# A change to a kernel

A Trainium2 kernel in raw Bass. Each change is traced through the code before it is run; then its result is given, and at the end why.

## The inputs

From the reference program:

~~~python
D_MODEL = 1024
BATCH = 1
SEQ = 1024
DEPTH = 2
CTX_LEN = 256
GRID_W = 64
N_MIXERS = 2
N_HEADS = 16
N_KV_HEADS = 4
HEAD_DIM = D_MODEL // N_HEADS
GROUP = N_HEADS // N_KV_HEADS
Q_WIDTH = N_HEADS * HEAD_DIM
KV_WIDTH = N_KV_HEADS * HEAD_DIM
WINDOW = 128
Q_BLOCK = 128
ROPE_BASE = 10000.0
AXIS_ROT = HEAD_DIM // 2
F_GROUPS = 4
N_EXPERTS = 64
TOP_K = 8
N_EXPERT_GROUPS = 8
TOPK_GROUPS = 4
EXPERT_FF = D_MODEL // 4
SHARED_FF = D_MODEL // 4
ROUTED_SCALE = 2.5
MOE_BLOCK = 128
N_ATTN_LAYERS = (DEPTH + N_MIXERS - 1) // N_MIXERS
N_FNET_LAYERS = DEPTH // N_MIXERS
DEEPNORM_ALPHA = (2.0 * DEPTH) ** 0.25
DEEPNORM_BETA = (8.0 * DEPTH) ** -0.25
LN_EPS = 1e-5
MOD_EPS = 1e-6
kernel_name = "hybrid_swa_fnet_moe_diffusion_trunk"
_drawn_inputs = setup_inputs
def setup_inputs(seed: int = 0) -> dict:
    key = jax.random.key(seed)
    ks = jax.random.split(key, 20)
    f32 = jnp.float32
    D = D_MODEL
    def nrm(k, shape, s):
        return jax.random.normal(k, shape, f32) * s
    qkv_col_scale = jnp.concatenate([jnp.ones((Q_WIDTH + KV_WIDTH,), f32),
                                     jnp.full((KV_WIDTH,), DEEPNORM_BETA, f32)])
    return {
        "x": nrm(ks[0], (BATCH, SEQ, D), 1.0),
        "c": nrm(ks[1], (BATCH, D), 1.0),
        "ctx": nrm(ks[2], (BATCH, CTX_LEN, D), 1.0),
        "c_ctx": nrm(ks[3], (D,), 1.0),
        "w_ada": nrm(ks[4], (DEPTH, D, 6 * D), D ** -0.5),
        "b_ada": nrm(ks[5], (DEPTH, 6 * D), 0.02),
        "ln_g": 1.0 + nrm(ks[6], (DEPTH, 2, D), 0.02),
        "ln_b": nrm(ks[7], (DEPTH, 2, D), 0.02),
        "attn_w_qkv": nrm(ks[8], (N_ATTN_LAYERS, D, Q_WIDTH + 2 * KV_WIDTH), D ** -0.5) * qkv_col_scale,
        "attn_w_o": nrm(ks[9], (N_ATTN_LAYERS, Q_WIDTH, D), Q_WIDTH ** -0.5 * DEEPNORM_BETA),
        "attn_sinks": nrm(ks[10], (N_ATTN_LAYERS, N_HEADS), 0.5),
        "fnet_w": nrm(ks[11], (N_FNET_LAYERS, D, D), D ** -0.5 * DEEPNORM_BETA),
        "router_w": nrm(ks[12], (DEPTH, D, N_EXPERTS), D ** -0.5),
        "router_bias": nrm(ks[13], (DEPTH, N_EXPERTS), 0.01),
        "exp_w_gate": nrm(ks[14], (DEPTH, N_EXPERTS, D, EXPERT_FF), D ** -0.5),
        "exp_w_up": nrm(ks[15], (DEPTH, N_EXPERTS, D, EXPERT_FF), D ** -0.5),
        "exp_w_down": nrm(ks[16], (DEPTH, N_EXPERTS, EXPERT_FF, D), EXPERT_FF ** -0.5 * DEEPNORM_BETA),
        "sh_w_gate": nrm(ks[17], (DEPTH, D, SHARED_FF), D ** -0.5),
        "sh_w_up": nrm(ks[18], (DEPTH, D, SHARED_FF), D ** -0.5),
        "sh_w_down": nrm(ks[19], (DEPTH, SHARED_FF, D), SHARED_FF ** -0.5 * DEEPNORM_BETA),
    }
def setup_inputs(seed=0):
    import zlib
    import numpy as np
    out = dict(_drawn_inputs(seed))
    spreads = {}
    factors = {'attn_sinks': 8.0}
    for name, (base, spread) in spreads.items():
        noise = np.random.default_rng([zlib.crc32(name.encode()), seed]).standard_normal(out[name].shape)
        drawn = base * np.exp(spread * noise) if base else spread * noise
        out[name] = __import__('jax').numpy.asarray(drawn.astype(out[name].dtype))
    for name, factor in factors.items():
        out[name] = (out[name] * factor).astype(out[name].dtype)
    return out
~~~

## The kernel

This version passes the check below. Parts that the changes do not touch are left out, as marked.

~~~python
from contextlib import ExitStack
import numpy as np
import concourse.bass as bass
from concourse import mybir
F32 = mybir.dt.float32
BF16 = mybir.dt.bfloat16
I32 = mybir.dt.int32
U32 = mybir.dt.uint32
ALU = mybir.AluOpType
ACT = mybir.ActivationFunctionType
AX = mybir.AxisListType.X
ds = bass.ds
# ... lines 13 to 19 left out
HEADS, KV_HEADS, HD = 16, 4, 64
# ... lines 21 to 75 left out
def at_least(eng, sem, value):
    if not isinstance(value, int) or value > 0:
        eng.wait_ge(sem, value)
# ... lines 79 to 112 left out
    before = np.where(p[:, None] <= p[None, :], 0, gone)
    after = np.where(p[None, :] <= p[:, None], 0, gone)
# ... lines 115 to 156 left out
def trunk(nc, A, out):
# ... lines 158 to 164 left out
    with ExitStack() as whole:
# ... lines 166 to 233 left out
        def project_qkv(kT, v, modc, mask, sink):
# ... lines 235 to 240 left out
            with ExitStack() as ctx:
# ... lines 242 to 279 left out
                own, mod_own, rope_own = sem("ada_own"), sem("mod_own"), sem("rope_own")
# ... lines 281 to 298 left out
                with nc.Block(no_gpsimd_drain=True) as block:
# ... lines 300 to 362 left out
                    def _(dve):
                        link = Links(dve, own)
# ... lines 365 to 412 left out
                        def add_slices(s, half):
                            for n in range(begin[s, half], begin[s, half] + bursts[s, half]):
                                l, q, k, h = place(n)
                                dve.wait_ge(later_in[n % len(later)], 16 * (n // len(later) + 1))
                                at_least(dve, acc_done, n - 1)
# ... lines 418 to 460 left out
                    def _(act):
# ... lines 462 to 472 left out
                        for s in range(N + 2):
# ... lines 474 to 488 left out
                            if CT <= s - 2 < N:
                                t = s - 2 - CT
                                act.wait_ge(T_done, s - 1)
                                at_least(act, q_out, t * 16)
# ... lines 493 to 496 left out
                    def _(pe):
# ... lines 498 to 518 left out
                        def whole_rows(g):
# ... lines 520 to 522 left out
                            at_least(pe, sum_done, g)
# ... lines 524 to 566 left out
                            if s >= N:
                                whole_rows(2 * (s - N) + 1)
        def attend(kT, v, w_o, oT, first_q, mask, sink):
            W = 3 * P
            S = W + CTX
            SC = HD ** -0.5
            H, KC, PAIRS = HEADS, S // P, HEADS // 2
            N = NT * PAIRS
            with ExitStack() as ctx:
                sb, ps, sem = pools(ctx)
                qT = first_q[:].rearrange("p (i k c) -> p i k c", i=2, k=KT)
                identb = sb("identb", [P, P], BF16)
                nsink = sb("nsink", [P, H])
                mx, nm = sb("mx", [P, 2, 2]), sb("nm", [P, H])
                rs, es, den = sb("row_sum", [P, H]), sb("sink_exp", [P, H // 2]), sb("den", [P, H // 2])
                share = sb("share", [P, 4, P])
                spread = sb("den_spread", [P, 4, 2, HD])
                prob = sb("prob", [P, 2, 2, S])
                pT = sb("pT", [P, 2, 4, S])
                zero = logits[:].rearrange("p t e -> p (t e)")
                pair = [ps(f"pair{i}", [P, 1536]) for i in range(2)]
                psO, psR = ps("att_o", [P, 4, P]), ps("att_den", [P, 4, P])
                set_up, own = sem("att_set_up"), sem("att_own")
                q_in = [sem(f"q_in{i}") for i in range(2)]
                w_in, zeroed, zero_out = sem("w_o_in"), sem("zero_rows_done"), sem("zero_rows_out")
                far_mm, score_mm, max_done, exp_done = sem("far_mm"), sem("score_mm"), sem("max_done"), sem("exp_done")
                T_first, T_rest, copied_a, copied_d, pv_mm, o_done = (sem(n) for n in (
                    "probT_first", "probT_rest", "probT_a", "probT_d", "pv_mm", "o_done"))
                sink_in, sink_done, den_own, den_done, spread_done, den_mm, share_done = (sem(n) for n in (
                    "sink_in", "sink_done", "den_own", "den_done", "den_spread_done", "den_mm", "share_done"))
                def heads(p):
                    t, j = divmod(p, PAIRS)
                    c, half, a = j // 4, j // 2 % 2, j % 2
                    return t, (2 * c + a) * 4 + 2 * half
                def near_tiles(t):
                    return range(max(0, t - 1), min(NT, t + 2))
                def width(p):
                    near = len(near_tiles(p // PAIRS)) * P
                    return near, near + CTX
                def slot(t, j):
                    near = near_tiles(t)
                    return near[j] + 1 if j < len(near) else NT + 2 + j - len(near)
                def halves_of(p, buf):
                    s = width(p)[1]
                    return [buf[:, j * s:(j + 1) * s] for j in range(2)]
                with nc.Block(no_gpsimd_drain=True) as block:
                    @block.sync
                    def _(sp):
                        def load(t):
                            sp.dma_start(qT[:, t % 2].rearrange("p k c -> p (k c)"), q_dram[t]).then_inc(q_in[t % 2], 16)
                        sp.wait_ge(q_out, 16 * NT)
                        for a in range(2):
                            for c in range(2):
                                first = (2 * c + a) * 4 * HD
                                sp.dma_start(w_o[a * HD:(a + 1) * HD, 4 * c:4 * c + 4],
                                             A["attn_w_o"][0, first:first + 4 * HD].rearrange("(i p) n -> p i n", p=HD)).then_inc(w_in, 16)
                        sp.wait_ge(zeroed, 1)
                        sp.dma_start(u_dram[DUMMY:, :].rearrange("p (h c) -> p h c", h=2),
                                     zero.unsqueeze(1).to_broadcast([P, 2, D // 2])).then_inc(zero_out, 16)
                        for l in range(DEPTH):
                            half = y_dram[l].rearrange("(n p j) (h c) -> j h p n c", p=P, j=2, h=2)
                            for h in range(2):
                                sp.dma_start(half[1, h], zero.unsqueeze(1).to_broadcast([P, YROWS // P, D // 2])).then_inc(zero_out, 16)
                                sp.dma_start(half[0, h, :, NT], zero).then_inc(zero_out, 16)
                        for t in range(2, NT):
                            sp.wait_ge(score_mm, PAIRS * (t - 1))
                            load(t)
                        sp.wait_ge(w_in, 64)
                        sp.wait_ge(zero_out, 16 + 64 * DEPTH)
                    @block.gpsimd
                    def _(pool):
                        pool.memset(zero, 0.0).then_inc(zeroed, 1)
                        pool.wait_ge(zeroed, 1)
                        for n in range(2 * NT):
                            pool.wait_ge(den_done, n + 1)
                            at_least(pool, den_mm, n)
                            pool.tensor_copy(spread[:], den[:].rearrange("p (a i) -> p i a", a=2).unsqueeze(3).to_broadcast([P, 4, 2, HD])
                                             ).then_inc(spread_done, 1)
                    @block.vector
                    def _(dve):
# ... lines 647 to 658 stand in the diff
                            dve.scalar_tensor_tensor(out=nm[:, h:h + 2], in0=mx[:, p % 2], scalar=-SC, in1=nsink[:, h:h + 2],
                                                     op0=ALU.mult, op1=ALU.min).then_inc(max_done, 1)
                        def copy(p):
                            q = p // 2
                            dve.wait_ge(T_first, p + 1)
                            at_least(dve, pv_mm, 2 * q - 2)
                            two = pT[:, q % 2, p % 2 * 2:p % 2 * 2 + 2].rearrange("p s c -> p (s c)")
                            dve.tensor_copy(two[:, 0:512], pair[p % 2][:, 0:512]).then_inc(copied_d, 1)
                        def sinks(n):
                            c = n % 2
                            dve.wait_ge(max_done, 4 * n + 4)
                            at_least(dve, den_done, n)
                            dve.tensor_tensor(es[:], sink[:, 8 * c:8 * c + 8], nm[:, 8 * c:8 * c + 8], ALU.add).then_inc(sink_in, 1)
                        def denominators(n):
                            c = n % 2
                            dve.wait_ge(sink_done, n + 1)
                            dve.wait_ge(exp_done, 8 * n + 8)
                            at_least(dve, spread_done, n)
                            dve.tensor_tensor(es[:], rs[:, 8 * c:8 * c + 8], es[:], ALU.add).then_inc(den_own, 1)
                            dve.wait_ge(den_own, n + 1)
                            dve.reciprocal(den[:], es[:]).then_inc(den_done, 1)
                        def divide(n):
                            t, c = n // 2, n % 2
# ... lines 682 to 700 stand in the diff
                            t, h = heads(p)
                            act.wait_ge(max_done, p + 1)
                            at_least(act, T_rest, p - 1)
                            if p % 4 == 0:
                                at_least(act, den_done, p // 4 - 1)
                            for j in range(2):
                                act.activation(prob[:, p % 2, j, 0:width(p)[1]], halves_of(p, pair[p % 2])[j], ACT.Exp, scale=SC,
                                               bias=nm[:, h + j:h + j + 1], accum_out=rs[:, h + j:h + j + 1]).then_inc(exp_done, 1)
                        def copy(p):
                            q = p // 2
                            act.wait_ge(T_rest, p + 1)
                            at_least(act, pv_mm, 2 * q - 2)
                            two = pT[:, q % 2, p % 2 * 2:p % 2 * 2 + 2].rearrange("p s c -> p (s c)")
                            act.activation(two[:, 512:2 * width(p)[1]], pair[p % 2][:, 512:2 * width(p)[1]], ACT.Copy).then_inc(copied_a, 1)
                        def sinks(n):
                            act.wait_ge(sink_in, n + 1)
                            act.activation(es[:], es[:], ACT.Exp).then_inc(sink_done, 1)
                        def shares(n):
                            act.wait_ge(den_mm, n + 1)
                            at_least(act, o_done, n)
                            act.activation(share[:], psR[:], ACT.Copy).then_inc(share_done, 1)
                        exps(0)
                        for p in range(N):
                            copy(p)
                            if p % 4 == 2:
                                sinks(p // 4)
                            if p >= 4 and p % 4 == 0:
                                shares(p // 4 - 1)
                            if p + 1 < N:
                                exps(p + 1)
                        shares(N // 4 - 1)
                    @block.tensor
                    def _(pe):
                        pe.wait_ge(set_up, 1)
                        def scores(p):
                            t, h = heads(p)
                            kv, k = h // 4, h // 2
                            if p % PAIRS == 0:
                                at_least(pe, q_in[t % 2], t // 2 * 16)
                            at_least(pe, copied_a, p - 1)
                            at_least(pe, copied_d, p - 1)
                            sc, tiles, (W, S) = halves_of(p, pair[p % 2]), near_tiles(t), width(p)
                            q = [qT[j * HD:(j + 1) * HD, t % 2, k] for j in range(2)]
                            near = [kT[j * HD:(j + 1) * HD, kv, slot(t, 0) * P:slot(t, 0) * P + W] for j in range(2)]
                            far = [kT[j * HD:(j + 1) * HD, kv, (NT + 2) * P:(NT + 2) * P + CTX] for j in range(2)]
                            if len(tiles) < 3:
                                for j in range(2):
                                    last = pe.matmul(sc[j][:, W:S], q[j], far[j], start=True, stop=True)
                                last.then_inc(far_mm, 1)
                                for j in range(2):
                                    pe.matmul(sc[j][:, 0:W], q[j], near[j], start=True, stop=False)
                            else:
                                pe.matmul(sc[0][:, W + P:S], q[0], far[0][:, P:CTX], start=True, stop=True).then_inc(far_mm, 1)
                                pe.matmul(sc[1][:, W:S], q[1], far[1], start=True, stop=True)
                                pe.matmul(sc[0][:, W:W + P], q[0], far[0][:, 0:P], start=True, stop=True)
                                pe.wait_ge(far_mm, p + 1)
                                for j in (1, 0):
                                    pe.matmul(sc[j][:, 0:W], q[j], near[j], start=True, stop=False)
                            edge = [i for i, k in enumerate(tiles) if k != t]
                            for j in range(2):
                                over = sc[j][:, 0:W].rearrange("p (s c) -> p s c", c=P)[:, edge[0]:edge[-1] + 1:2]
                                last = pe.matmul(over, identb[:], mask[:, tiles[edge[0]] - t + 1:tiles[edge[-1]] - t + 2:2], start=False, stop=True)
                            last.then_inc(score_mm, 1)
                        def turn(p):
                            S = width(p)[1]
                            for j in range(2):
                                pe.wait_ge(exp_done, 2 * p + j + 1)
                                for k in range(S // P):
                                    if j == 0 and k == 512 // P:
                                        last.then_inc(T_first, 1)
                                        pe.wait_ge(exp_done, 2 * p + 2)
                                    last = pe.transpose(halves_of(p, pair[p % 2])[j][:, k * P:(k + 1) * P], prob[:, p % 2, j, k * P:(k + 1) * P], ident[:])
                                if S == 512 and j == 0:
                                    last.then_inc(T_first, 1)
                            last.then_inc(T_rest, 1)
                        def values(q, some):
                            t, qd = divmod(q, 4)
                            c, half = divmod(qd, 2)
                            if some[0] == 0:
                                pe.wait_ge(copied_a, 2 * q + 2)
                                pe.wait_ge(copied_d, 2 * q + 2)
                                if half == 0:
                                    at_least(pe, o_done, 2 * t + c)
                            S = width(2 * q)[1]
                            for j in some:
                                if j >= S // P:
                                    continue
                                for a in range(2):
                                    kv = 2 * c + a
# ... lines 790 to 793 left out
                        def denominators(n):
                            pe.wait_ge(spread_done, n + 1)
                            at_least(pe, share_done, n)
# ... lines 797 to 810 left out
        def mix(layer, src, w, logits, place, moving, ids, skey, slots, small,
                hot, pad, idx, xg, own_sems, first_mm, yo_out, load_in, load_down, expert):
            with ExitStack() as ctx:
# ... lines 814 to 864 left out
                own, hown, rown = sem("mix_own"), sem("sh_own"), sem("route_own")
# ... lines 866 to 876 left out
                with nc.Block(no_gpsimd_drain=True) as block:
# ... lines 878 to 917 left out
                    def _(dve):
                        tt, ts = dve.tensor_tensor, dve.tensor_scalar
                        def norms(t):
                            link = Links(dve, own, t * 9)
# ... lines 922 to 926 left out
                            at_least(dve, u_out[t % 2], t // 2 * 16)
# ... lines 928 to 930 left out
                        def turn_blocks(t):
                            dve.wait_ge(u_done, t + 1)
                            at_least(dve, uT_done, t)
# ... lines 934 to 996 left out
                        link(dve.tensor_reduce(tot, wt, AX, ALU.add))
# ... lines 998 to 1006 left out
                        link(dve.tensor_reduce(keycol, kd, AX, ALU.add))
                        link(ts(gt, key, keycol, None, ALU.is_gt))
                        link(dve.tensor_reduce(rank, gt, AX, ALU.add))
# ... lines 1010 to 1033 left out
                        dve.tensor_reduce(pad[:, 0:1], psG[:, 0, 0:2], AX, ALU.add)
# ... lines 1035 to 1042 left out
                    def _(act):
# ... lines 1044 to 1066 left out
                        def store(t):
                            act.wait_ge(d_mm, t + 1)
                            at_least(act, yo_out[t % 2], t // 2 * 16)
# ... lines 1070 to 1106 left out
                    def _(pe):
                        def mixed(t):
                            if t >= 1:
                                pe.wait_ge(own, 9 * (t - 1) + 1)
# ... lines 1111 to 1120 left out
                        def turn_h(t):
                            pe.wait_ge(h_done, t + 1)
                            at_least(pe, l_done, t + DEEP - 1 if t < NT - DEEP - 1 else t + DEEP if t < NT - DEEP else NT)
# ... lines 1124 to 1131 left out
                        def score(t, turned_h):
                            pe.wait_ge(uT_done, t + 1)
                            at_least(pe, l_done, t)
                            at_least(pe, hT_done, turned_h)
# ... lines 1136 to 1201 left out
        def experts(layer, place, moving, ids, skey, ring, slots, small, w_in, wd_in, load_in, load_down, expert, spent,
# ... lines 1203 to 1208 left out
            with ExitStack() as ctx:
# ... lines 1210 to 1258 left out
                with nc.Block(no_gpsimd_drain=True) as block:
# ... lines 1260 to 1294 left out
                    def _(pool):
# ... lines 1296 to 1306 left out
                        def add(b, par):
                            pool.wait_ge(y_done, b + 1)
                            pool.wait_ge(out_idx, b + 1)
                            at_least(pool, added, b * 16)
# ... lines 1311 to 1330 left out
                    def _(dve):
# ... lines 1332 to 1343 left out
                        def indices(b, par, lag):
# ... lines 1345 to 1348 left out
                            dve.tensor_reduce(w_all[:, ds(b, 1)], pick[:, 3:6], AX, ALU.add)
                            dve.tensor_reduce(pad[:, 0:1], pick[:, 0:2], AX, ALU.add)
# ... lines 1351 to 1361 left out
                        def turn_blocks(b, par):
                            dve.wait_ge(gathered[par], 16 * (b // 2 + 1))
                            at_least(dve, moved, b - HAND)
# ... lines 1365 to 1395 left out
                        def weigh(b, par, before):
                            dve.wait_ge(d_mm, b + 2)
                            at_least(dve, added, before)
                            dve.scalar_tensor_tensor(out=yo[:, par], in0=psD[:].rearrange("p a b -> p (a b)"), scalar=w_all[:, ds(b, 1)], in1=gate2,
                                                     op0=ALU.mult, op1=ALU.mult).then_inc(y_done, 1)
                        def targets(b, par, before):
                            at_least(dve, added, before)
# ... lines 1403 to 1405 left out
                        def overflow():
# ... lines 1407 to 1415 left out
                            link(dve.tensor_reduce(nblk[:], cmp8, AX, ALU.add))
# ... lines 1417 to 1420 left out
                            link(dve.tensor_reduce(rb[:], le[:], AX, ALU.add))
                            link(dve.tensor_reduce(kb[:], lep[:], AX, ALU.max))
# ... lines 1423 to 1425 left out
                            link(dve.tensor_reduce(capb[:], lep[:], AX, ALU.add))
                            link(tt(lep[:], sel[:], idf[:], ALU.mult))
                            link(dve.tensor_reduce(rowf[:, 2:3], lep[:], AX, ALU.add))
# ... lines 1429 to 1631 left out
        def finish(layer):
            SLOTS, Z = 3, 3
            with ExitStack() as ctx:
# ... lines 1635 to 1646 left out
                with nc.Block(no_gpsimd_drain=True) as block:
# ... lines 1648 to 1672 left out
                    def _(dve):
                        halved = ident[:].rearrange("p (r j) -> p r j", j=2)
                        dve.tensor_tensor(pairs[:], halved[:, :, 0], halved[:, :, 1], ALU.add).then_inc(paired, 1)
                        def joined(t):
                            dve.wait_ge(y_mm, t + 1)
                            at_least(dve, x_done, t - Z + 1)
# ... lines 1679 to 1685 left out
                        def scaled(t):
                            dve.wait_ge(z_mid, t + 1)
                            dve.wait_ge(ready, t + 1)
                            at_least(dve, x_out[t % 2], t // 2 * 16)
# ... lines 1690 to 1701 left out
                    def _(act):
                        for t in range(NT):
                            at, zt = slice(t, t + 1), z[:, t % Z]
                            act.wait_ge(z_done, t + 1)
                            at_least(act, sq_done, t - 1)
# ... lines 1707 to 1723 left out
        def fourier(layer, fT, w_f):
# ... lines 1725 to 1730 left out
            with ExitStack() as ctx:
# ... lines 1732 to 1757 left out
                paired, y_mm, ln_in, own, x_done = (sem(n) for n in ("paired", "y_summed", "ln_in", "fin_own", "x_done"))
# ... lines 1759 to 1766 left out
                with nc.Block(no_gpsimd_drain=True) as block:
# ... lines 1768 to 1825 left out
                    def _(dve):
# ... lines 1827 to 1831 left out
                        def fold(k):
                            j, m = divmod(k, 2)
                            dve.wait_ge(u_made, 2 * j + 2)
                            at_least(dve, T_mm, k - 1)
                            tt(pm[:, m], u[:, 2 * j % 3], u[:, (2 * j + 1) % 3], ALU.subtract if m else ALU.add).then_inc(folded, 1)
                        for i, t in enumerate(TURN):
                            link = Links(dve, own, i * 4)
# ... lines 1839 to 1872 left out
                    def _(act):
# ... lines 1874 to 1914 left out
                        def turned(k):
                            act.wait_ge(T_mm, k + 1)
                            at_least(act, feat_mm, 2 * (k - 1))
# ... lines 1918 to 1950 left out
                        for g in range(FG):
                            act.wait_ge(B_mm, g + 1)
                            at_least(act, used, g - 1)
# ... lines 1954 to 1956 left out
                    def _(pe):
                        def total(i):
                            pe.wait_ge(y_in[i % 3], 16 * (i // 3 + 1))
                            if i >= 1:
                                pe.wait_ge(own, 4 * (i - 1) + 1)
# ... lines 1962 to 1984 left out
                        def turn(k):
                            pe.wait_ge(folded, k + 1)
                            at_least(pe, uT_done, k)
# ... lines 1988 to 1990 left out
                        def features(k):
# ... lines 1992 to 1994 left out
                            for c in range(2):
                                at_least(pe, F_done, 2 * (k - 1) + c + 1)
# ... lines 1997 to 2029 left out
                        for g in range(FG):
                            s, at = 3 * (g % 2), g * FGW
                            at_least(pe, used, g - 1)
# ... lines 2033 to 2116 left out
~~~

## The check

Each version is built for the chip and then run in the instruction-level simulator with its race detector on. The run must end, and the outputs must be finite and agree with the reference within bounds. A version can fail by a data race, a semaphore race, a deadlock, NaN or inf, wrong values, a read of memory that it has not written, or a refusal by the build. The simulator fills memory that was never written with NaN and refuses most reads of bytes that still belong to an earlier tile. The race detector takes semaphore waits and drains, with what follows from them, as order. Queue order serves between TensorE's matmuls and transposes, except in the row-tile case below; on another engine it does not order a compute instruction's write after an earlier compute instruction's read, whatever the distance. It also counts as data races, when nothing orders them, two engines on one PSUM bank and 32-partition quadrant, reads included; two matmuls from different row tiles of one tiling mode into one bank and quadrant; and two Pool instructions in which different Q7 cores both read or both write the same 16 partitions, the cores being counted from each operand's start partition. A wait on an engine's compute instruction covers its earlier compute instructions. Most reads of SBUF or PSUM bytes last written under another tensor's name are refused, padding included.

## Change 1, to the kernel above

~~~diff
--- before.py
+++ after.py
@@ -647,12 +647,13 @@
                         dve.tensor_copy(identb[:], ident[:]).then_inc(set_up, 1)
                         dve.tensor_scalar(nsink[:], sink[:], -1.0, None, ALU.mult).then_inc(set_up, 1)
                         dve.wait_ge(set_up, 2)
-                        def top(p):
-                            t, h = heads(p)
+                        def largest(p, j):
                             dve.wait_ge(score_mm, p + 1)
                             at_least(dve, max_done, p - 1)
-                            dve.tensor_reduce(mx[:, p % 2], pair[p % 2][:, 0:2 * width(p)[1]].rearrange("p (a s) -> p a s", a=2), AX, ALU.max).then_inc(own, 1)
-                            dve.wait_ge(own, p + 1)
+                            dve.tensor_reduce(mx[:, p % 2, j:j + 1], halves_of(p, pair[p % 2])[j], AX, ALU.max).then_inc(own, 1)
+                        def shift(p):
+                            t, h = heads(p)
+                            dve.wait_ge(own, 2 * p + 2)
                             if p % 4 == 0:
                                 at_least(dve, sink_in, p // 4 - 1)
                                 at_least(dve, exp_done, 2 * (p - 4))
@@ -682,19 +683,23 @@
                             dve.wait_ge(share_done, n + 1)
                             dve.wait_ge(pv_mm, 4 * n + 4)
                             dve.tensor_tensor(oT[:, 4 * c:4 * c + 4, t * P:(t + 1) * P], psO[:], share[:], ALU.mult).then_inc(o_done, 1)
-                        top(0)
-                        top(1)
+                        largest(0, 0)
+                        largest(0, 1)
+                        shift(0)
                         for p in range(N + 2):
+                            if p + 1 < N:
+                                largest(p + 1, 0)
                             if p < N:
                                 copy(p)
+                            if p + 1 < N:
+                                largest(p + 1, 1)
+                                shift(p + 1)
                             if p % 4 == 2 and p < N:
                                 sinks(p // 4)
                             if p % 4 == 3 and p < N:
                                 denominators(p // 4)
                             if p >= 5 and p % 4 == 1:
                                 divide(p // 4 - 1)
-                            if p + 2 < N:
-                                top(p + 2)
                     @block.scalar
                     def _(act):
                         def exps(p):
~~~

### Trace

1. Hunks, in order.
 - Hunk 1 replaces `top(p)` by `largest(p, j)` and `shift(p)`. `largest` reduces one half of `pair[p % 2]` into `mx[:, p % 2, j:j + 1]` and adds 1 to `own`. `shift` keeps `nm` and `max_done`, and its wait on `own` becomes `2 * p + 2`.
 - Hunk 2 replaces the opening `top(0)`, `top(1)` by both halves of pair 0 and `shift(0)`. In trip p, `largest(p + 1, 0)` stands before `copy(p)`, and `largest(p + 1, 1)` and `shift(p + 1)` stand after it. `top(p + 2)` at the trip's end goes.

2. Operands. `mx` is `[P, 2, 2]`, so `mx[:, p % 2, j:j + 1]` is `[P, 1]`. The input `halves_of(p, pair[p % 2])[j]` is `[P, S]`, with S = 512 for edge tiles (t = 0 or 7) and 640 otherwise. Reducing along X gives one value per partition, which matches. The old view split `0:2*S` as a = 2, so half j was columns j·S to (j+1)·S; the new slices are the same columns. The source is one fp32 tensor in PSUM and the output is in SBUF, which the Vector engine may do: the Trainium skill's PSUM page limits it to at most one PSUM tensor input per instruction. Half 1 at S = 640 covers columns 640 to 1279, banks 1 and 2; the old read also crossed banks. `shift` reads `mx[:, p % 2]`, two columns, both written by then.

3. Count of `own`. Each p adds 2, in order 0,0 then 1,1 and so on.
 - `shift(0)` waits 2 after two increments.
 - `shift(1)`, trip 0, waits 4: `largest(1,0)` and `largest(1,1)` make 4.
 - `shift(63)`, trip 62, waits 128 after 128 increments.
 The increments precede the wait on the same queue, and all printed increments of this semaphore are the Vector engine's, so no other increment can meet the value. Some PE lines (790-793, 797-810) are not printed; no printed line outside this function waits on `own`. The wait is needed, since the Trainium skill's Vector page says the pipeline drain does not make a same-engine read-after-write safe; it covers both halves.

4. Could `mx` be overwritten while `shift(p - 2)` still reads it? `at_least(dve, max_done, p - 1)` stands in every `largest`. For p = 2 it waits 1, which is `shift(0)`; for p = 33 it waits 32, which is `shift(31)`. Those shifts are issued earlier: `shift(0)` before the loop, `shift(31)` in trip 30, while `largest(33, 0)` is in trip 32. Write after read is ordered by a semaphore, not by the queue, and the wait can always be met.

5. Could `nm` be overwritten too early? Its sixteen columns recur every 8 pairs. For p = 8, `shift(8)` runs in trip 7 and waits `sink_in` >= 1 and `exp_done` >= 8. `sinks(0)` ran in trip 2. `exp_done` 8 is pairs 0 to 3, the first users of columns 0 to 7. Pairs 9 to 11 follow the same wait on the same queue, so the columns of group 0 are free for all of them. At p = 60 the waits are 14 and 112: groups up to 13 finished, and group 13 is the last user of that half. Closed by those two `at_least` lines, unchanged.

6. Is anything else on `pair[(p+1) % 2]` during the two reduces? Take p = 10, reading `pair[1]`.
 - PE: `dve.wait_ge(score_mm, 12)` puts the reads after all score matmuls of pair 11. The next PE writes are `turn(11)`, behind `pe.wait_ge(exp_done, 2 * p + j + 1)`.
 - ACT: `exps(11)` waits `max_done` 12, hence `shift(11)`, hence `own` 24, both reduces. ACT's `copy(9)` of the same banks finished before `scores(11)`, which waits `copied_a` >= 10.
 A wait on a compute instruction covers its engine's earlier compute ones, so `max_done` orders half 0 as well as half 1. No bank is shared by two engines without an order, reads included.
 During `largest(11, 1)` ACT may be in `copy(10)`, but that is `pair[0]`, three other banks.

7. The place with real risk: `shift(p + 1)` now stands behind `copy(p)`, where `top(p + 1)` stood before it. Does `copy(p)` need, through some chain, `max_done` p + 2?
 `copy(p)` waits `T_first` p + 1 and `pv_mm` 2q - 2. `T_first` comes from `turn(p)`, which needs `exp_done` 2p + 1 and 2p + 2, from `exps(p)`, which needs `max_done` p + 1, that is `shift(p)`, issued in trip p - 1. Only `exps(p + 1)` needs `max_done` p + 2, and ACT issues it after its own `copy(p)`, which waits `T_rest` p + 1. So ACT already runs `turn(p)` before anything that uses `shift(p + 1)`; no work before `turn(p)` can rest on it without having blocked before.

8. Does `largest(p + 1, 0)` before `copy(p)` block? It waits `score_mm` p + 2. `scores(p + 1)` waits copies up to pair p - 1 only. The PE main loop is not printed, but the old Vector order had `top(p + 1)` at the end of trip p - 1, immediately before `copy(p)`. That is the same place in the queue with the same wait, so `scores(p + 1)` cannot depend on `copy(p)` in the unseen order. For trip 0: `largest(1, 0)` waits `score_mm` 2, as `top(1)` did.

9. The other users of `max_done`. `sinks(n)` in trip 4n + 2 waits 4n + 4. `shift(4n + 3)` is issued in that trip just before it and brings the count to 4n + 4. For n = 0: trip 2 has `shift(3)`, count 4, then `sinks(0)`. For n = 15: trip 62 has `shift(63)`, count 64. ACT in that trip does `copy(2)`, then its `sinks(0)` on `sink_in` 1, then `exps(3)` on `max_done` 4; both are reachable.
 `denominators(0)` in trip 3 waits `exp_done` 8, through `exps(3)`, already enabled. `shift(4)` ahead of it waits `sink_in` >= 0 and `exp_done` >= 0. For n = 1, `shift(8)` waits `exp_done` 8, already required by `denominators(0)`.
 `exps(4)` in ACT's trip 3 waits `den_done` >= 0; `exps(8)` waits 1, from trip 3. No circle appears.

10. `divide` at p = 5 waits `share_done` 1 and `pv_mm` 4. ACT's `shares(0)` is issued in its trip 4, before `exps(5)`. The Vector queue has issued `shift(6)` by then, and the old queue had `top(6)` there too. The `divide` order is unchanged relative to `shift(p + 1)`. In the last trips 64 and 65 both guards `p + 1 < N` fail; `divide(15)` runs at p = 65. Pairs 0 to 63 each get two reduces, one shift and one copy.

11. Weighing. Values are the same maxima and the same `nm`. The riskiest new access is the half-by-half read of `pair` and the writes of `mx` around `copy(p)`; `dve.wait_ge(own, 2 * p + 2)` closes the write-then-read and `at_least(dve, max_done, p - 1)` the reuse. The delayed `max_done` closes through ACT's own order. The forecast is a pass; what remains is the unprinted PE loop.

Verdict before the run: it passes the check (chance of passing: 94 in 100).

### Result

The version passed the check. It also gave the right result on a Trainium2 chip.

## Why change 1 passed

A near version failed with a data race:

~~~text
PsumBankConflict: PSUM bank conflict (core 0): DVE READ(pair0_5) and the earlier Activation READ(pair0_5) both use PSUM bank 1, partitions 0-31, and nothing orders them: the earlier instruction is Activation instruction #83 and engine DVE is only synchronized with Activation instructions through #80.
Prior Instruction I-2760 : ACT Activation wait:S[max_done_5]>=17 out=[dt.float32@prob_5_set:[[2560, 128], [1, 640]], dt.float32@row_sum_5_set:[[16, 128], [1, 1]]] in=[dt.float32@pair0_5_set:[[1536, 128], [1, 640]], dt.float32@nm_5_set:[[16, 128], [1, 1]], 0.125, 0] func=ActivationFunctionType.Exp  update:S[exp_done_5]++1
[cut]
~~~

From that version to this one (the hunks that bear on the fault; one other is left out):

~~~diff
--- before.py
+++ after.py
@@ -648,14 +648,15 @@
                         dve.tensor_scalar(nsink[:], sink[:], -1.0, None, ALU.mult).then_inc(set_up, 1)
                         dve.wait_ge(set_up, 2)
-                        def top(p, j):
+                        def largest(p, j):
+                            dve.wait_ge(score_mm, p + 1)
+                            at_least(dve, max_done, p - 1)
+                            dve.tensor_reduce(mx[:, p % 2, j:j + 1], halves_of(p, pair[p % 2])[j], AX, ALU.max).then_inc(own, 1)
+                        def shift(p):
                             t, h = heads(p)
-                            dve.wait_ge(score_mm, p + 1)
-                            at_least(dve, max_done, 2 * (p - 2) + j + 1)
-                            dve.tensor_reduce(mx[:, p % 2, j:j + 1], halves_of(p, pair[p % 2])[j], AX, ALU.max).then_inc(own, 1)
-                            dve.wait_ge(own, 2 * p + j + 1)
+                            dve.wait_ge(own, 2 * p + 2)
                             if p % 4 == 0:
                                 at_least(dve, sink_in, p // 4 - 1)
                                 at_least(dve, exp_done, 2 * (p - 4))
-                            dve.scalar_tensor_tensor(out=nm[:, h + j:h + j + 1], in0=mx[:, p % 2, j:j + 1], scalar=-SC, in1=nsink[:, h + j:h + j + 1],
+                            dve.scalar_tensor_tensor(out=nm[:, h:h + 2], in0=mx[:, p % 2], scalar=-SC, in1=nsink[:, h:h + 2],
                                                      op0=ALU.mult, op1=ALU.min).then_inc(max_done, 1)
                         def copy(p):
@@ -683,13 +684,15 @@
                             dve.wait_ge(pv_mm, 4 * n + 4)
                             dve.tensor_tensor(oT[:, 4 * c:4 * c + 4, t * P:(t + 1) * P], psO[:], share[:], ALU.mult).then_inc(o_done, 1)
-                        for j in range(2):
-                            top(0, j)
+                        largest(0, 0)
+                        largest(0, 1)
+                        shift(0)
                         for p in range(N + 2):
                             if p + 1 < N:
-                                top(p + 1, 0)
+                                largest(p + 1, 0)
                             if p < N:
                                 copy(p)
                             if p + 1 < N:
-                                top(p + 1, 1)
+                                largest(p + 1, 1)
+                                shift(p + 1)
                             if p % 4 == 2 and p < N:
                                 sinks(p // 4)
@@ -702,9 +705,9 @@
                         def exps(p):
                             t, h = heads(p)
+                            act.wait_ge(max_done, p + 1)
                             at_least(act, T_rest, p - 1)
                             if p % 4 == 0:
                                 at_least(act, den_done, p // 4 - 1)
                             for j in range(2):
-                                act.wait_ge(max_done, 2 * p + j + 1)
                                 act.activation(prob[:, p % 2, j, 0:width(p)[1]], halves_of(p, pair[p % 2])[j], ACT.Exp, scale=SC,
                                                bias=nm[:, h + j:h + j + 1], accum_out=rs[:, h + j:h + j + 1]).then_inc(exp_done, 1)
~~~

The risk is a PSUM bank that two halves share. At S = 640 half 0 is columns 0 to 639 and half 1 is 640 to 1279; a bank holds 512 fp32 values, so both touch bank 1. The reduce of half 1 and ACT's exponential of half 0 must therefore be ordered, though they share no column.

`act.wait_ge(max_done, p + 1)` keeps this right. The count comes from `shift(p)`, which follows `dve.wait_ge(own, 2 * p + 2)`, so both reduces are complete.

The near version added to `max_done` once per half, and ACT waited `2 * p + j + 1` for each. Its message shows ACT waiting for 17, which is p = 8, j = 0: t = 1, so 640 columns of `pair0`. The DVE instruction is cut, but the code leaves only `top(8, 1)`: `copy` reads only columns 0 to 511, bank 0, and the later reduces of `pair0` wait for scores that wait for ACT's `copy(8)`. ACT needed only half 0's maximum, and nothing ordered the two reads.

The rule is that two engines may not be on one bank and quadrant unordered, reads included. It stands in the message and in the Trainium skill's PSUM page, which measured ScalarE-read against VectorE-read as a collision. The near version on a chip: not run.

The trace in hindsight. The forecast was right. Step 6 decided it: `exps(11)` waits `max_done` 12, hence `own` 24, "both reduces". Step 7 has two slips that leave its conclusion standing: `turn(p)` runs on PE, and ACT only waits for it through `T_rest`; and `exps(p + 1)` is not the only user of `max_done` p + 2, since the Vector engine's `sinks` and `largest(p + 3, j)` wait on it too. In step 9, "that trip" with `copy(2)` is trip 2, not trip 62.

Step 2 saw half 1 cover "banks 1 and 2", but no step says that half 0 reaches bank 1 as well, which is why the wait for both reduces matters. Step 11 named the half-by-half read of `pair` and the writes of `mx` as the riskiest new access, but gave waits for `mx` only; the near run points to the `pair` bank.

Steps 7, 8 and 11 leaned on the left-out PE loop, step 8 by way of the old queue order. The pass settles that no deadlock arises there.

To carry over. When a PSUM reduction is split into parts so that another engine may start on a part early, compute the banks of each part: if two parts share a bank and quadrant, the other engine's access must be ordered with every read there, one way or the other, even when the columns are disjoint.
